# A change to a kernel

A Trainium2 kernel in Tile. Each change is traced through the code before it is run; then its result is given, and at the end why.

## The inputs

From the reference program:

~~~python
D_MODEL = 1024
BATCH = 1
SEQ = 256
DEPTH = 1
MIX_WIDTH = D_MODEL
SGU_GROUPS = 4
SGU_CH = D_MODEL // 8
SGU_WIDTH = SGU_GROUPS * SGU_CH
CHUNK = 128
DIFF_HEADS = 4
DIFF_QK_DIM = D_MODEL // 16
DIFF_V_DIM = 2 * DIFF_QK_DIM
DIFF_QK_WIDTH = DIFF_HEADS * 2 * DIFF_QK_DIM
DIFF_WIDTH = DIFF_HEADS * DIFF_V_DIM
Q_BLOCK = 128
IN_WIDTH = 2 * SGU_WIDTH + 2 * DIFF_QK_WIDTH + DIFF_WIDTH
MEM_LEN = 256
MEM_HEADS = 4
MEM_HEAD_DIM = D_MODEL // MEM_HEADS
MEM_WIDTH = MEM_HEADS * MEM_HEAD_DIM
N_GROUPS = 4
EXPERTS_PER_GROUP = 8
N_EXPERTS = N_GROUPS * EXPERTS_PER_GROUP
TOP_K = 2
D_EXPERT = D_MODEL // 2
EXPERT_BLOCK = 128
RMS_EPS = 1e-6
LN_EPS = 1e-5
DEPTH_2 = 2
N_A_LAYERS = (DEPTH_2 + 1) // 2
N_B_LAYERS = DEPTH_2 - N_A_LAYERS
HEAD_DIM = 64
MEM_WIDTH_2 = MEM_HEADS * HEAD_DIM
PRIMARY_WIDTH = D_MODEL - MEM_WIDTH_2
B_HEADS = PRIMARY_WIDTH // HEAD_DIM
CONV_CH = PRIMARY_WIDTH
CONV_WIDTH = 31
D_FF = 256 * ((8 * D_MODEL // 3 + 255) // 256)
MOBA_BLOCK = 256
def setup_inputs(seed=0):
    out = dict(first_inputs(seed))
    for name, value in second_inputs(seed + 1).items():
        if name != "x":
            out[name + "_2"] = value
    return out
def setup_inputs(seed=0):
    import zlib
    import numpy as np
    out = dict(_drawn_inputs(seed))
    spreads = {}
    factors = {'sgu_ln_b': 4.055,
     'lambda_k1': 4.47,
     'lambda_q2': 4.519,
     'norm_xq': 2.751,
     'norm_mem': 3.775,
     'b_router_group': 18.62,
     'b_router_expert': 7.278,
     'ffn1_norm_g_2': 8.0,
     'mix_norm_g_2': 8.0,
     'mem_norm_g_2': 8.0,
     'mem_q_norm_g_2': 8.0,
     'mem_k_norm_g_2': 8.0,
     'ffn2_norm_g_2': 8.0,
     'a_dw_bias_2': 33.752,
     'a_ln_g_2': 64.0,
     'a_ln_b_2': 64.0,
     'kv_norm_g_2': 36.081,
     'k_norm_g_2': 33.023,
     'b_q_norm_g_2': 40.185}
    for name, (base, spread) in spreads.items():
        noise = np.random.default_rng([zlib.crc32(name.encode()), seed]).standard_normal(out[name].shape)
        drawn = base * np.exp(spread * noise) if base else spread * noise
        out[name] = __import__('jax').numpy.asarray(drawn.astype(out[name].dtype))
    for name, factor in factors.items():
        out[name] = (out[name] * factor).astype(out[name].dtype)
    return out
~~~

## The kernel

This version passes the check below. Parts that the changes do not touch are left out, as marked.

~~~python
import math
from contextlib import ExitStack
import concourse.bass as bass
import concourse.tile as tile
from concourse import mybir
from concourse._compat import with_exitstack
from concourse.masks import make_identity
F32 = mybir.dt.float32
F32R = mybir.dt.float32r
I32 = mybir.dt.int32
AF = mybir.ActivationFunctionType
ALU = mybir.AluOpType
AX = mybir.AxisListType
PSUM = bass.MemoryType.PSUM
P = 128
D = 1024
S = 256
NEG = -1.0e30
PIECES = 4
HALF = "half"
_MAGIC = 1.5 * 2.0**23
_FREQ = [1.0 / 500000.0 ** (i / 8.0) for i in range(8)]
def _parts(x, n, bits):
    out = []
    for _ in range(n):
        m, e = math.frexp(x)
        v = math.ldexp(round(math.ldexp(m, bits)), e - bits)
        out.append(v)
        x -= v
    return out
_TURN = _parts(1.0 / (2.0 * math.pi), 4, 11)
_ROWS = [
# ... lines 33 to 37 left out
class K:
    def __init__(self, ctx, tc, a, out):
        self.tc, self.nc, self.a, self.out = tc, tc.nc, a, out
        nc = self.nc
        E = ctx.enter_context
        self.const = E(tc.tile_pool(name="const", bufs=1))
        self.small = E(tc.tile_pool(name="small", bufs=4))
        self.xs = E(tc.tile_pool(name="xs", bufs=4))
        self.rings = [(E(tc.tile_pool(name="ring", bufs=3)), 3)]
        self.ps = E(tc.tile_pool(name="ps", bufs=4, space=PSUM))
        self.ring2 = E(ExitStack())
        self.sp = None
        self.n = self.turn = 0
        self.ident = self.const.tile([P, P], F32, name="ident")
        make_identity(nc, self.ident)
        self.ones = self.const.tile([P, P], F32, name="ones")
        nc.gpsimd.memset(self.ones, 1.0)
        self.mhalf = self.const.tile([P, 16], F32, name="mhalf")
        nc.gpsimd.memset(self.mhalf, -0.5)
        self.X = self.const.tile([P, 2, D], F32, name="X")
    def name(self, s):
        self.n += 1
        return f"{s}_{self.n}"
    def mm(self, out, l, r, start, stop):
        self.nc.tensor.matmul(out, l, r, start=start, stop=stop, skip_group_check=True)
    def bank(self, tag="mm"):
        return self.ps.tile([P, 512], F32, tag=tag, name=self.name(tag), bufs=4)
    def rsqrt(self, out, in_, scale, eps, w):
        nc = self.nc
        t = self.small.tile([P, 16], F32, tag="rsq", name=self.name("rsq"))
        nc.vector.tensor_scalar(t[: in_.shape[0], :w], in_, scale, eps, op0=ALU.mult, op1=ALU.add)
        nc.gpsimd.tensor_tensor(out=out, in0=t[: in_.shape[0], :w], in1=self.mhalf[: in_.shape[0], :w], op=ALU.pow)
    def first_rows(self):
        nc, a = self.nc, self.a
        g0 = self.const.tile([16, P], F32, name="g0")
        for i, nm in enumerate(("norm_mix", "norm_mem")):
            nc.sync.dma_start(g0[8 * i : 8 * i + 8, :], a[nm].rearrange("a (r p) -> (a r) p", p=P))
        self.G0 = self.const.tile([P, 16], F32, name="G0")
        t = self.bank()
        nc.tensor.transpose(t[:, :16], g0, self.ident[:16, :16])
        nc.vector.tensor_copy(self.G0, t[:, :16])
    def rows_to_partitions(self):
        nc, a = self.nc, self.a
        g1 = self.const.tile([P, P], F32, name="g1")
        g2 = self.const.tile([32, P], F32, name="g2")
        nc.gpsimd.memset(g1, 0.0)
        nc.gpsimd.memset(g2, 0.0)
        for tile_, rows in ((g1, _ROWS), (g2, _ROWS2)):
            for nm, r, n in rows:
                src = a[nm]
                if len(src.shape) == 2:
                    src = src.rearrange("a d -> (a d)")
                nc.scalar.dma_start(tile_[r : r + n, :], src.rearrange("(r p) -> r p", p=P))
        rows = [a[nm][l : l + 1, :] for l in range(2) for nm in ("mem_q_norm_g_2", "mem_k_norm_g_2")]
        rows += [a["k_norm_g_2"].rearrange("(o d) -> o d", o=1), a["b_q_norm_g_2"]]
        for i, r in enumerate(rows):
            for h in range(2):
                nc.scalar.dma_start(g2[18 + i : 19 + i, h * 64 : h * 64 + 64], r)
        self.G = self.const.tile([P, P], F32, name="G")
        self.G2 = self.const.tile([P, 32], F32, name="G2")
# ... lines 98 to 101 left out
        nc.vector.tensor_copy(self.G2, t[:, P : P + 32])
        self.grow = {nm: r for nm, r, _ in _ROWS}
    def load(self, src, pieces=1):
        n = src.shape[1]
        v = self.raw().rearrange("p (a b) -> p a b", a=n)
        for i in range(pieces):
            c = slice(i * n // pieces, (i + 1) * n // pieces)
            self.nc.sync.dma_start(v[:, c], src[:, c])
        return v
    def raw(self):
        order = [r for r, n in self.rings for _ in range(n)]
        self.turn += 1
        return order[self.turn % len(order)].tile([P, 2048], F32, tag="raw", name=self.name("raw"))
    def split(self, v):
        nc = self.nc
        k, n = v.shape[1], v.shape[2]
        hi = self.sp.tile([P, 2048], F32R, tag="hi", name=self.name("hi"))
        lo = self.sp.tile([P, 2048], F32R, tag="lo", name=self.name("lo"))
        v = v.rearrange("p a b -> p (a b)")
        for i in range(PIECES):
            c = slice(i * 2048 // PIECES, (i + 1) * 2048 // PIECES)
            nc.scalar.activation(hi[:, c], v[:, c], AF.Copy)
            nc.vector.tensor_tensor(out=lo[:, c], in0=v[:, c], in1=hi.bitcast(F32)[:, c], op=ALU.subtract)
        return hi.rearrange("p (a b) -> p a b", a=k), lo.rearrange("p (a b) -> p a b", a=k)
    def wcols(self, w, c0, n=256, pieces=1):
        self.wcols_last = self.split(self.load(w[:, c0 : c0 + n].rearrange("(k p) n -> p k n", p=P), pieces))
        return self.wcols_last
    def wrows(self, w, r0, c0=0, n=1024):
        kk = 2048 // n
        return self.split(self.load(w[r0 : r0 + kk * P, c0 : c0 + n].rearrange("(k p) n -> p k n", p=P)))
    def xpair(self):
        return tuple(self.xs.tile([P, 8, S], F32R, tag="x", name=self.name("x")) for _ in range(2))
    def hilo(self, hi, lo, src, scale=None):
        nc = self.nc
        if scale is None:
            h = nc.scalar.activation(hi, src, AF.Copy)
            l = nc.vector.tensor_tensor(out=lo, in0=src, in1=hi.bitcast(F32), op=ALU.subtract)
        else:
            h = nc.scalar.activation(hi, src, AF.Copy, scale=scale)
            l = nc.vector.scalar_tensor_tensor(out=lo, in0=src, scalar=scale, in1=hi.bitcast(F32), op0=ALU.mult, op1=ALU.subtract)
        return h.ins, l.ins
    def xT(self, X, outs, part=range(4)):
        nc = self.nc
        for k2 in part:
            b = self.bank()
            for kk in range(2):
                for t in range(2):
                    k = 2 * k2 + kk
                    nc.tensor.transpose(b[:, kk * S + t * P : kk * S + (t + 1) * P], X[:, t, k * P : (k + 1) * P], self.ident)
            for kk in range(2):
                k = 2 * k2 + kk
                for (h, l), g in outs:
                    self.behind = self.hilo(h[:, k, :], l[:, k, :], b[:, kk * S : (kk + 1) * S], g[:, k : k + 1])
    def gain(self, nm, l=0):
        r = self.grow[nm] + 8 * l
        return self.G[:, r : r + 8]
    def stats(self, X, behind=None):
        nc = self.nc
        if behind is not None:
            with self.tc.issue_after(behind[0]):
                return self.stats(X)
        ss = self.small.tile([P, 2], F32, tag="ss", name=self.name("ss"))
        rs = self.small.tile([P, 2], F32, tag="rs", name=self.name("rs"))
        for t in range(2):
            junk = self.small.tile([P, D], F32, tag="junk", name=self.name("junk"), bufs=1)
            nc.scalar.activation(junk, X[:, t, :], AF.Square, accum_out=ss[:, t : t + 1])
        self.rsqrt(rs, ss, 1.0 / D, 1e-6, 2)
        return rs
    def tokens_to_rows(self, rs):
        nc = self.nc
        b = self.bank()
        for t in range(2):
            dg = self.small.tile([P, P], F32, tag="diag", name=self.name("diag"), bufs=2)
            nc.vector.tensor_scalar(dg, self.ident, rs[:, t : t + 1], None, op0=ALU.mult)
            self.mm(b[:, t * P : (t + 1) * P], self.ones, dg, True, True)
        o = self.small.tile([P, S], F32, tag="rsb", name=self.name("rsb"), bufs=2)
        nc.scalar.activation(o, b[:, :S], AF.Copy)
        return o
    def proj_T(self, bank, w, x, js=(0, 1), k_outer=False, more=None):
        (wh, wl), (xh, xl) = w, x
        ks = range(8)
        order = [(k, j) for k in ks for j in js] if k_outer else [(k, j) for j in js for k in ks]
        for n, (k, j) in enumerate(order):
            if n == 4 and more is not None:
                more()
            o = bank[:, j * S : (j + 1) * S]
            c = slice(j * P, (j + 1) * P)
            self.mm(o, wh[:, k, c], xh[:, k, :], k == 0 and (j == 0 or not k_outer), False)
            self.mm(o, wh[:, k, c], xl[:, k, :], False, False)
            self.mm(o, wl[:, k, c], xh[:, k, :], False, k == 7)
    def wtok(self, w, c0):
        return [self.wrows(w, 512 * kk, c0, 512) for kk in range(2)]
    def tok512(self, w, c0, x, tag="mm", pre=None, more=None):
        banks = [[self.bank(tag)] for _ in range(2)]
        for kk in range(2):
            if kk and more is not None:
                more()
            self.proj_tok(banks, pre[kk] if pre else self.wrows(w, 512 * kk, c0, 512), x, 4 * kk, 4, kk == 0, kk == 1)
        return [b[0] for b in banks]
    def proj_tok(self, banks, w, x, k0, nk, first, last, width=512, halves=None, ts=(0, 1)):
        (wh, wl), (xh, xl) = w, x
        for hf in range(len(banks[0])) if halves is None else halves:
            c = slice(hf * width, (hf + 1) * width)
            for t in ts:
                ts_ = slice(t * P, (t + 1) * P)
                o = banks[t][hf][:, :width]
                for k in range(nk):
                    self.mm(o, xh[:, k0 + k, ts_], wh[:, k, c], first and k == 0, False)
                    self.mm(o, xh[:, k0 + k, ts_], wl[:, k, c], False, False)
                    self.mm(o, xl[:, k0 + k, ts_], wh[:, k, c], False, last and k == nk - 1)
    def add_ring(self, name, n, side=None):
        pool = self.ring2.enter_context(self.tc.tile_pool(name=name, bufs=n, side=side, reuse_waits="tile"))
        self.rings.append((pool, n))
    def out_proj(self, w, x, order=(0, 1, 2, 3), ahead=None):
        nc = self.nc
        banks = [[self.bank("acc") for _ in range(2)] for _ in range(2)]
# ... lines 218 to 222 left out
        if ahead is not None:
            ahead()
        def add(hf):
            for t in range(2):
                o = self.X[:, t, hf * 512 : (hf + 1) * 512]
                nc.vector.tensor_tensor(out=o, in0=banks[t][hf], in1=o, op=ALU.add)
        yield from self.last(banks, wt, x, 2 * order[3], 2, add)
    def last(self, banks, w, x, k0, nk, add):
        self.proj_tok(banks, w, x, k0, nk, False, True, halves=(0,))
        add(0)
        self.proj_tok(banks, w, x, k0, nk, False, True, halves=(1,), ts=(0,))
        yield HALF
        self.proj_tok(banks, w, x, k0, nk, False, True, halves=(1,), ts=(1,))
        add(1)
    def turn_over(self, gen, outs):
        for v in gen:
            if v is HALF:
                self.xT(self.X, outs, range(2))
        return lambda: self.xT(self.X, outs, range(2, 4))
def softmax_rows(k, src, n, scale, pool, tag, sum_out=None):
    nc = k.nc
    mx = k.small.tile([P, 4], F32, tag="smx", name=k.name("smx"))
    nc.vector.tensor_reduce(out=mx[:, 0:1], in_=src, axis=AX.X, op=ALU.max)
    if isinstance(scale, float):
        nc.vector.tensor_scalar(mx[:, 1:2], mx[:, 0:1], -scale, None, op0=ALU.mult)
    else:
        nc.vector.tensor_scalar(mx[:, 1:2], mx[:, 0:1], scale, -1.0, op0=ALU.mult, op1=ALU.mult)
    e = pool.tile([P, S], F32, tag=tag, name=k.name(tag))
    nc.scalar.activation(e[:, :n], src, AF.Exp, bias=mx[:, 1:2], scale=scale, accum_out=mx[:, 2:3])
    nc.vector.reciprocal(mx[:, 3:4], mx[:, 2:3])
    return e, mx[:, 3:4]
def step(*gens):
    for g in gens:
        next(g, None)
def drain(*gens):
    for g in gens:
        for _ in g:
            pass
class First:
    def __init__(self, k, ctx):
        self.k = k
        E, tc = ctx.enter_context, k.tc
        k.sp = E(tc.tile_pool(name="split1", bufs=2))
        self.wb = E(tc.tile_pool(name="mixb", bufs=1))
        self.w2 = E(tc.tile_pool(name="mix2", bufs=2))
        k.rings.append((E(tc.tile_pool(name="ring1", bufs=1)), 1))
    def tmp(self, nm, *shape):
        return self.w2.tile([P, *shape], F32, tag="w2k", name=self.k.name(nm), bufs=4)
    def constants(self, w1):
        k, nc, a = self.k, self.k.nc, self.k.a
        bias = w1.tile([P, 4, S], F32, name="alibi")
# ... lines 274 to 280 left out
        self.lng = w1.tile([P, 512], F32, name="lng")
        self.lnb = w1.tile([P, 512], F32, name="lnb")
        self.sgb = w1.tile([P, 4, P], F32, name="sgb")
# ... lines 284 to 286 left out
        self.sw = w1.tile([P, 4, P], F32, name="sw")
# ... lines 288 to 290 left out
        self.lq = w1.tile([1, 4, 64], F32, name="lq")
        for i, nm in enumerate(("lambda_q1", "lambda_k1", "lambda_q2", "lambda_k2")):
            nc.scalar.dma_start(self.lq[:, i, :], a[nm])
        k.rows_to_partitions()
    def lam(self, w1):
        k, nc, lq = self.k, self.k.nc, self.lq
        lm = w1.tile([1, 8], F32, name="lm")
        lp = w1.tile([1, 2, 64], F32, name="lp")
# ... lines 299 to 306 left out
        self.nlam = w1.tile([P, 1], F32, name="nlam")
        nc.vector.tensor_copy(self.nlam, b[:, 0:1])
    def head(self, h):
        k, nc, w2 = self.k, self.k.nc, self.w2
# ... lines 311 to 316 left out
        s = w2.tile([P, 2, 3 * P], F32, tag="ds", name=k.name("ds"))
        st = k.small.tile([P, 4, 2, 2], F32, tag="dst", name=k.name("dst"))
# ... lines 319 to 336 left out
        pT = w2.tile([P, 3, P], F32, tag="pT", name=k.name("pT"))
# ... lines 338 to 344 left out
        o = w2.tile([P, 2, P], F32, tag="do", name=k.name("do"))
# ... lines 346 to 355 left out
    def memory(self, m, mrs):
# ... lines 357 to 359 left out
        self.mkT = self.wb.tile([P, 8, S], F32, name="mkT")
        self.mv = self.wb.tile([P, 2, D], F32, name="mv")
# ... lines 362 to 370 left out
        for hf in range(2):
# ... lines 372 to 405 left out
    def run(self, sec):
        k, nc, a, tc = self.k, self.k.nc, self.k.a, self.k.tc
        X, w2 = k.X, self.w2
        w_in = a["w_in"][0]
        pool = tc.tile_pool(name="mixa", bufs=1, side="right")
        w1 = pool.__enter__()
        x = k.xpair()
        k.xT(X, [(x, k.G0[:, 0:8])])
        uT = w1.tile([P, 4, S], F32, name="uT")
        banks = [k.bank() for _ in range(2)]
        k.proj_T(banks[0], k.wcols(w_in, 0, pieces=4), x, k_outer=True)
        rs = k.stats(X)
        k.proj_T(banks[1], k.wcols(w_in, 256), x, (0,))
        rsb = k.tokens_to_rows(rs)
        rsb2 = rsb[:, None, :].broadcast_to([P, 2, S])
        self.rs8 = k.small.tile([P, 2], F32, tag="rs8", name="rs8")
# ... lines 422 to 429 left out
        vn = w1.tile([P, 2, 512], F32, name="vn")
        for t in range(2):
            v, sq = self.tmp("gv", 4, P), self.tmp("gsq", 4, P)
            st = k.small.tile([P, 16], F32, tag="gst", name=k.name("gst"))
# ... lines 434 to 445 left out
        M = k.load(a["mem"][0].rearrange("(t p) d -> p t d", p=P))
        self.qT = w1.tile([P, 4, S], F32, name="qT")
        self.kT = w1.tile([P, 4, S], F32, name="kT")
# ... lines 449 to 459 left out
        self.val = w1.tile([P, 2, 512], F32, name="val")
# ... lines 461 to 467 left out
        at = {2 * h + d: [] for h in range(4) for d in (0, 2, 3, 5)}
        for h in range(4):
            for d in (0, 2, 3, 5):
                at.setdefault(2 * h + d, []).append(heads[h])
        for i in range(12):
            step(*at.get(i, []))
            step(mem)
            if i == 1:
                wt = k.bank()
                swT = w1.tile([P, 4, P], F32, name="swT")
# ... lines 478 to 480 left out
            if i in (3, 5):
                g2 = (i - 3) // 2
                b = k.bank()
                for gg in range(2):
                    for t in range(2):
                        g = 2 * g2 + gg
                        k.mm(b[:, gg * S + t * P : gg * S + (t + 1) * P], vn[:, t, g * P : (g + 1) * P], swT[:, g, :], True, True)
                sg = self.tmp("sg", 2, 2, P)
                nc.vector.tensor_tensor(out=sg, in0=b.rearrange("p (g t c) -> p g t c", g=2, t=2),
# ... lines 490 to 494 left out
        drain(k.out_proj(a["w_out"][0], cat))
        pool.__exit__(None, None, None)
        k.add_ring("ring2", 4, "right")
        other = sec.mem_kv(0, w2)
# ... lines 499 to 503 left out
        def query(h):
            b = k.bank()
            k.proj_T(b, k.wcols(a["w_q_mem"][0], 256 * h), x, k_outer=h == 0)
            q = self.tmp("mq", 2, S)
            nc.scalar.activation(q, b.rearrange("p (a b) -> p a b", a=2), AF.Copy)
            heads.append(self.mem_head(h, q, rs16, "acc" if h < 2 else "mm"))
        rs = k.stats(X)
        rs16 = k.small.tile([P, 2], F32, tag="rs16", name="rs16")
# ... lines 512 to 526 left out
        step(out, heads[3])
        drain(out)
C = 64
class Moe:
    def __init__(self, k):
        self.k = k
    def route(self, w1, other):
        k, nc, a = self.k, self.k.nc, self.k.a
        X = k.X
        rev = w1.tile([P, 36], F32, name="rev")
        nc.gpsimd.iota(rev[:, :4], pattern=[[-1, 4]], base=4, channel_multiplier=0, allow_small_or_imprecise_dtypes=True)
        nc.gpsimd.iota(rev[:, 4:], pattern=[[-1, 32]], base=32, channel_multiplier=0, allow_small_or_imprecise_dtypes=True)
        self.iota = k.const.tile([P, P], F32, name="iota")
        nc.gpsimd.iota(self.iota, pattern=[[1, P]], base=0, channel_multiplier=0, allow_small_or_imprecise_dtypes=True)
        up = w1.tile([P, P], F32, name="up")
        nc.gpsimd.affine_select(out=up, in_=k.ones, pattern=[[1, P]], base=0, channel_multiplier=-1, compare_op=ALU.is_gt, fill=0.0)
        wr = w1.tile([P, 8, 36], F32, name="wr")
        nc.gpsimd.dma_start(wr[:, :, :4], a["w_router_group"][0].rearrange("(k p) n -> p k n", p=P))
        nc.gpsimd.dma_start(wr[:, :, 4:], a["w_router_expert"][0].rearrange("(k p) n -> p k n", p=P))
        br = w1.tile([P, 36], F32, name="br")
# ... lines 547 to 565 left out
        L = w1.tile([P, 2, 36], F32, name="L")
# ... lines 567 to 574 left out
        def bc(v, *shape):
            return v.broadcast_to([P, *shape])
        def first_max(x, n, mx, oh, rv):
            nc.vector.tensor_reduce(out=mx, in_=x, axis=AX.X, op=ALU.max)
            tt(out=oh, in0=x, in1=bc(mx[:, :, None], 2, n), op=ALU.is_equal)
            tt(out=oh, in0=oh, in1=bc(rv[:, None, :], 2, n), op=ALU.mult)
            nc.vector.tensor_reduce(out=f, in_=oh, axis=AX.X, op=ALU.max)
            tt(out=oh, in0=oh, in1=bc(f[:, :, None], 2, n), op=ALU.is_equal)
        def vec(nm, *shape):
            return w1.tile([P, *shape], F32, name=nm)
# ... lines 585 to 603 left out
        rb = k.bank()
        k.mm(rb[:, 0:32], up, A[:, 0, :], True, True)
        k.mm(rb[:, 32:64], k.ones, A[:, 0, :], False, False)
        k.mm(rb[:, 32:64], up, A[:, 1, :], False, True)
        k.mm(rb[:, 64:96], k.ones, A[:, 0, :], False, False)
        k.mm(rb[:, 64:96], k.ones, A[:, 1, :], False, True)
        self.slot = k.const.tile([P, 2, 32], F32, name="r_slot")
        nc.vector.scalar_tensor_tensor(out=self.slot, in0=rb[:, :64].rearrange("p (t e) -> p t e", t=2), scalar=1.0, in1=A,
# ... lines 612 to 615 left out
        self.most = k.const.tile([P, 1], I32, name="most")
# ... lines 617 to 625 left out
        self.W = k.const.tile([P, 2, 32], F32, name="r_W")
        tt(out=self.W, in0=o1, in1=o2, op=ALU.add)
    def onehot(self, w2, slot, n, j0=0):
        k, nc = self.k, self.k.nc
        c = S // n if n > 1 else P
        oh = w2.tile([P, 2, S], F32R, tag="oh", name=k.name("oh"))[:, :, : n * c]
        for t in range(2):
            nc.vector.tensor_tensor(out=oh[:, t, :].rearrange("p (e j) -> p e j", e=n), in0=slot[:, t, :, None].broadcast_to([P, n, c]),
                                    in1=self.iota[:, None, :c].broadcast_to([P, n, c]), op=ALU.is_equal)
        return oh
    def gather(self, w2, oh):
        k, nc = self.k, self.k.nc
        g = k.gain("norm_ffn")
        n = oh.shape[2]
        xg = w2.tile([P, 8, S], F32, tag="xg", name=k.name("xg"))[:, :, :n]
        for k2 in range(4):
            b = k.bank()
            for kk in range(2):
                i = 2 * k2 + kk
                for t in range(2):
                    for j, tx in enumerate((self.th, self.tl)):
                        k.mm(b[:, kk * n : (kk + 1) * n], tx[:, t, i * P : (i + 1) * P], oh[:, t, :], t == 0 and j == 0, t == 1 and j == 1)
            i = 2 * k2
            nc.vector.tensor_tensor(out=xg[:, i : i + 2, :], in0=b[:, : 2 * n].rearrange("p (a b) -> p a b", a=2),
                                    in1=g[:, i : i + 2][:, :, None].broadcast_to([P, 2, n]), op=ALU.mult)
        return xg
    def scatter_side(self, w2, oh, W):
        k, nc = self.k, self.k.nc
        b = k.bank()
        ohf = oh.bitcast(F32)
        for t in range(2):
            nc.tensor.transpose(b[:, t * P : (t + 1) * P], ohf[:, t, :], k.ident)
        n = W.shape[2]
        for t in range(2):
            k.mm(b[:, S : S + n], ohf[:, t, :], W[:, t, :], t == 0, t == 1)
        ohT = w2.tile([P, S], F32R, tag="ohT", name=k.name("ohT"))
        ws = w2.tile([P, 1], F32, tag="ws", name=k.name("ws"))
        nc.scalar.activation(ohT, b[:, :S], AF.Copy)
        for j in range(n):
            p = slice(j * (P // n), (j + 1) * (P // n))
            nc.vector.tensor_copy(ws[p, :], b[p, S + j : S + j + 1])
        return ohT, ws
    def hidden(self, w2, gb, ub):
        k, nc = self.k, self.k.nc
        h = w2.tile([P, 512], F32, tag="mh", name=k.name("mh"))
        nc.scalar.activation(h, gb, AF.Silu)
        nc.vector.tensor_tensor(out=h, in0=h, in1=ub, op=ALU.mult)
        return h
    def hidden_T(self, w2, h):
        k, nc = self.k, self.k.nc
        hb = k.bank()
        for f in range(4):
            nc.tensor.transpose(hb[:, f * P : (f + 1) * P], h[:, f * P : (f + 1) * P], k.ident)
        hT = w2.tile([P, 4, P], F32, tag="mhT", name=k.name("mhT"))
        nc.scalar.activation(hT, hb.rearrange("p (f s) -> p f s", f=4), AF.Copy)
        return hT
    def combine(self, w2, y, ohT, ws):
        k, nc = self.k, self.k.nc
        yh = w2.tile([P, D], F32R, tag="yh", name=k.name("yh"))
        yl = w2.tile([P, D], F32R, tag="yl", name=k.name("yl"))
        for hf in range(2):
            c = slice(hf * 512, (hf + 1) * 512)
            k.hilo(yh[:, c], yl[:, c], y[hf], ws)
        def go(halves=(0, 1)):
            for hf in halves:
                c = slice(hf * 512, (hf + 1) * 512)
                for t in range(2):
                    b = k.bank("acc")
                    k.mm(b, ohT[:, t * P : (t + 1) * P], yh[:, c], True, False)
                    k.mm(b, ohT[:, t * P : (t + 1) * P], yl[:, c], False, True)
                    nc.vector.tensor_tensor(out=k.X[:, t, c], in0=b, in1=k.X[:, t, c], op=ALU.add)
        return go
    def load(self, w, half, rows, pool=None):
        src = w[half * rows * P : (half + 1) * rows * P, :].rearrange("(k p) n -> p k n", p=P)
        if pool is None:
            return self.k.load(src)
        t = self.k.xs.tile([P, 8, S], F32, tag="x", name=self.k.name("oraw"))
        v = t.rearrange("p a b -> p (a b)").rearrange("p (a b) -> p a b", a=rows)
        self.k.nc.sync.dma_start(v, src)
        return v
    def pair(self, w2, e, xg, side, pending):
        k, nc, a = self.k, self.k.nc, self.k.a
        o = (e % 4) * C
        banks = []
        for nm in ("w_gate", "w_up"):
            b = k.bank()
            for half in range(2):
                w = [self.load(a[nm][0, e + j], half, 4) for j in range(2)]
                for i in range(4):
                    kk = 4 * half + i
                    for j in range(2):
                        k.mm(b[j * C : (j + 1) * C, :], xg[:, kk, o + j * C : o + (j + 1) * C], w[j][:, i, :], kk == 0, kk == 7)
            banks.append(b)
        h = self.hidden(w2, *banks)
        if pending is not None:
            pending()
        hT = self.hidden_T(w2, h)
        y = [k.bank("acc") for _ in range(2)]
        for hf in range(2):
            w = [k.load(a["w_down"][0, e + j, :, hf * 512 : (hf + 1) * 512].rearrange("(k p) n -> p k n", p=P)) for j in range(2)]
            for f in range(4):
                for j in range(2):
                    k.mm(y[hf][j * C : (j + 1) * C, :], hT[:, f, j * C : (j + 1) * C], w[j][:, f, :], f == 0, f == 3)
        return self.combine(w2, y, *side)
    def overflow(self, w2):
        k, nc, a, tc = self.k, self.k.nc, self.k.a, self.k.tc
        most = nc.values_load(self.most[0:1, 0:1], min_val=0, max_val=S)
        with tc.If(most > C):
            with tc.For_i(0, 32, 1) as e:
                se = w2.tile([P, 2, 1], F32, tag="se", name=k.name("se"))
                we = w2.tile([P, 2, 1], F32, tag="we", name=k.name("we"))
                nc.vector.tensor_copy(se, self.slot[:, :, bass.ds(e, 1)])
                nc.vector.tensor_copy(we, self.W[:, :, bass.ds(e, 1)])
                for r in range(2):
                    nc.vector.tensor_scalar(se, se, -float(C if r == 0 else P), None, op0=ALU.add)
                    oh = self.onehot(w2, se, 1)
                    xg = self.gather(w2, oh)
                    ohT, ws = self.scatter_side(w2, oh, we)
                    banks = []
                    for nm in ("w_gate", "w_up"):
                        b = k.bank()
                        for half in range(2):
                            w = self.load(a[nm][0, bass.ds(e, 1)].rearrange("o k n -> (o k) n"), half, 4)
                            for i in range(4):
                                k.mm(b, xg[:, 4 * half + i, :], w[:, i, :], half + i == 0, half + i == 4)
                        banks.append(b)
                    hT = self.hidden_T(w2, self.hidden(w2, *banks))
                    y = [k.bank("acc") for _ in range(2)]
                    for half in range(2):
                        w = self.load(a["w_down"][0, bass.ds(e, 1)].rearrange("o k n -> (o k) n"), half, 2)
                        for i in range(2):
                            for hf in range(2):
                                k.mm(y[hf], hT[:, 2 * half + i, :], w[:, i, hf * 512 : (hf + 1) * 512], half + i == 0, half + i == 2)
                    self.combine(w2, y, ohT, ws)()
    def run(self):
        k, nc, tc = self.k, self.k.nc, self.k.tc
        with ExitStack() as ctx:
            w2 = ctx.enter_context(tc.tile_pool(name="moe2", bufs=2, reuse_waits="tile"))
            k.rings.append((ctx.enter_context(tc.tile_pool(name="ring3", bufs=4, reuse_waits="tile")), 4))
            pending = None
            for q in range(8):
                oh = self.onehot(w2, self.slot[:, :, 4 * q : 4 * q + 4], 4)
                xg = self.gather(w2, oh)
                for p in range(2):
                    e = 4 * q + 2 * p
                    side = self.scatter_side(w2, oh[:, :, p * P : (p + 1) * P], self.W[:, :, e : e + 2])
                    pending = self.pair(w2, e, xg, side, pending)
                if q == 2:
                    pending()
                    pending = None
                    self.overflow(w2)
        del k.rings[1:]
        k.ring2.close()
        return pending
class Ffn:
    def __init__(self, k, w2, wg, wu, wd):
        self.k, self.w2, self.w = k, w2, (wg, wu, wd)
        self.pre = None
    def ahead(self):
        self.pre = [self.k.wcols(w, 0) for w in self.w[:2]]
    def run(self, x, more, stats, ahead=None):
        k, w2, nc = self.k, self.w2, self.k.nc
# ... lines 788 to 790 left out
        xh, xl = x
        def products(o, ws, kk, j, i, start):
            f = slice(j * P, (j + 1) * P)
            wh, wl = ws[i]
            k.mm(o, wh[:, kk, f], xh[:, kk, :], start, False)
            k.mm(o, wh[:, kk, f], xl[:, kk, :], False, False)
            k.mm(o, wl[:, kk, f], xh[:, kk, :], False, kk == 7)
        def gate_up(ws, j):
            b = k.bank()
            for i in range(2):
                for kk in range(8):
                    products(b[:, i * S : (i + 1) * S], ws, kk, j, i, kk == 0)
            return b
        def weights(c):
            return [k.wcols(w, 256 * c) for w in (wg, wu)]
        def hidden(banks):
            hh = w2.tile([P, 2, S], F32R, tag="hh", name=k.name("hh"))
            hl = w2.tile([P, 2, S], F32R, tag="hl", name=k.name("hl"))
            for j in range(2):
                g = w2.tile([P, S], F32, tag="g", name=k.name("g"), bufs=3)
                nc.vector.tensor_tensor(out=g, in0=banks[j][:, :S], in1=rsb, op=ALU.mult)
                nc.scalar.activation(g, g, AF.Silu)
                nc.vector.tensor_tensor(out=g, in0=g, in1=banks[j][:, S:], op=ALU.mult)
                k.hilo(hh[:, j, :], hl[:, j, :], g)
            return hh, hl
        def down(c, h):
            k.proj_tok(acc, k.wrows(wd, 256 * c), h, 0, 2, c == 0, False)
        def add(hf):
            for t in range(2):
                o = k.X[:, t, hf * 512 : (hf + 1) * 512]
                nc.vector.scalar_tensor_tensor(out=o, in0=acc[t][hf], scalar=half[:, t : t + 1], in1=o, op0=ALU.mult, op1=ALU.add)
        ws = self.pre or weights(0)
        b0 = [k.bank() for _ in range(2)]
        for kk in range(8):
            if kk == 2:
                more()
            for j in range(2):
                for i in range(2):
                    products(b0[j][:, i * S : (i + 1) * S], ws, kk, j, i, kk == 0 and i == 0)
        ws = weights(1)
        rs = stats()
        half = k.small.tile([P, 2], F32, tag="half", name=k.name("half"))
        nc.vector.tensor_scalar(half, rs, 0.5, None, op0=ALU.mult)
        yield
        b1 = [gate_up(ws, 0)]
        rsb = k.tokens_to_rows(rs)
        h = hidden(b0)
        b1.append(gate_up(ws, 1))
        prev = hidden(b1)
        down(0, h)
        yield
        for c in range(2, nch):
            ws = weights(c)
            h = hidden([gate_up(ws, j) for j in range(2)])
            down(c - 1, prev)
            prev = h
            yield
        w = k.wrows(wd, 256 * (nch - 1))
        if ahead is not None:
            ahead()
        yield from k.last(acc, w, prev, 0, 2, add)
def head_norm(k, pool, v, src, scale):
    nc = k.nc
    n = v.shape[1]
    sq = pool.tile([P, n, 64], F32, tag=f"hsq{n}", name=k.name("hsq"))
    st = k.small.tile([P, 32], F32, tag="hst", name=k.name("hst"))
    nc.scalar.activation(sq.rearrange("p h d -> p (h d)"), src, AF.Square, scale=scale)
    nc.scalar.activation(v.rearrange("p h d -> p (h d)"), src, AF.Copy, scale=scale)
    nc.vector.tensor_reduce(out=st[:, :n], in_=sq, axis=AX.X, op=ALU.add)
    k.rsqrt(st[:, 16 : 16 + n], st[:, :n], 1.0 / 64, 1e-6, n)
    nc.vector.tensor_tensor(out=v, in0=v, in1=st[:, 16 : 16 + n][:, :, None].broadcast_to([P, n, 64]), op=ALU.mult)
class Second:
    def __init__(self, k):
        self.k = k
        self.kv = []
    def mem_kv(self, l, w2):
        k, nc, a, w1 = self.k, self.k.nc, self.k.a, self.k.const
        M = k.load(a["mem_2"][0].rearrange("(t p) d -> p t d", p=P))
# ... lines 869 to 876 left out
        kT = w1.tile([P, 2, S], F32, name=f"nkT{l}")
        v = w1.tile([P, 2, S], F32, name=f"nv{l}")
        gg = w1.tile([P, 1], F32, name=f"ngg{l}")
        nc.vector.tensor_tensor(out=gg, in0=k.G2[:, 18 + 2 * l : 19 + 2 * l], in1=k.G2[:, 19 + 2 * l : 20 + 2 * l], op=ALU.mult)
        kk = w2.tile([P, 2, 4, 64], F32, tag="nk", name=k.name("nk"), bufs=1)
# ... lines 882 to 889 left out
        nc.scalar.activation(kT, pt.rearrange("p (i t) -> p i t", i=2), AF.Copy, scale=gg)
        self.kv.append((kT, v))
    def mem_attention(self, l, banks, rs, cat):
        k, nc, w2 = self.k, self.k.nc, self.w2
        kT, v = self.kv[l]
        q = w2.tile([P, 2, 4, 64], F32, tag="nk", name=k.name("nq"), bufs=1)
# ... lines 896 to 902 left out
        qT = w2.tile([P, 2, S], F32, tag="nqT", name=k.name("nqT"), bufs=1)
        nc.scalar.activation(qT, pt.rearrange("p (i t) -> p i t", i=2), AF.Copy)
        yield
        for i in range(2):
# ... lines 907 to 914 left out
            for j in range(2):
# ... lines 916 to 919 left out
                pT = w2.tile([P, 2, S], F32, tag="npT", name=k.name("npT"))
# ... lines 921 to 930 left out
    def softmax(self, src, n):
        e, rc = softmax_rows(self.k, src, n, 0.125, self.w2, "ne")
        self.k.nc.vector.tensor_scalar(e[:, :n], e[:, :n], rc, None, op0=ALU.mult)
        return e
    def conv_weights(self, c1):
        k, nc, a = self.k, self.k.nc, self.k.a
        src = a["a_dw_kernel_2"][0].rearrange("w o c -> w (o c)")
        self.wc = c1.tile([P, 6, 32], F32, name="wc")
        self.mask = c1.tile([P, 32], F32, name="cmask")
        nc.vector.tensor_reduce(out=self.mask, in_=k.ident.rearrange("p (s c) -> p c s", s=4), axis=AX.X, op=ALU.add)
        for half in range(2):
# ... lines 942 to 951 left out
    def conv(self, c1, x, more, cat, pre):
        k, nc, a = self.k, self.k.nc, self.k.a
        w_in = a["a_w_in_2"][0]
        h = c1.tile([P, 6, 288], F32, name="ch")
        y = c1.tile([P, 6, S], F32, name="cy")
# ... lines 957 to 959 left out
        def shifted(i0):
            h4 = c1.tile([P, 2, 4, 284], F32, tag="ch4", name=k.name("ch4"), bufs=2)
            for s in range(4):
                for b in range(4):
                    nc.scalar.dma_start(h4[32 * s : 32 * s + 32, :, b, :], h[32 * b : 32 * b + 32, i0 : i0 + 2, s : s + 284])
            h4s[i0], h4s[i0 + 1] = h4[:, 0], h4[:, 1]
        def taps(i):
            w = c1.tile([P, 4, 8, 32], F32, tag="wst", name=k.name("wst"), bufs=2)
            nc.gpsimd.tensor_tensor(out=w.rearrange("p g j c -> p (g j) c"), in0=self.wc[:, i, :, None].broadcast_to([P, 32, 32]),
                                    in1=self.mask[:, None, :].broadcast_to([P, 32, 32]), op=ALU.mult)
            return w
        def conv_pe(i, w):
            bk = k.bank()
            for j in range(8):
                for b in range(4):
                    k.mm(bk[32 * b : 32 * b + 32, :S], w[:, b, j, :], h4s[i][:, b, 4 * j : 4 * j + S], j == 0, j == 7)
            nc.scalar.activation(y[:, i, :], bk[:, :S], AF.Identity, bias=k.G2[:, i : i + 1])
        def glu(c, ba, bg):
            g = c1.tile([P, 2, S], F32, tag="cg", name=k.name("cg"))
            u = c1.tile([P, 2, S], F32, tag="cu", name=k.name("cu"))
            nc.vector.tensor_tensor(out=g, in0=bg.rearrange("p (a b) -> p a b", a=2), in1=rsb2, op=ALU.mult)
            nc.scalar.activation(g, g, AF.Sigmoid)
            nc.vector.tensor_tensor(out=u, in0=ba.rearrange("p (a b) -> p a b", a=2), in1=rsb2, op=ALU.mult)
            nc.vector.tensor_tensor(out=h[:, 2 * c : 2 * c + 2, 30:286], in0=u, in1=g, op=ALU.mult)
            shifted(2 * c)
# ... lines 985 to 1011 left out
        mean = c1.tile([P, S], F32, name="cmean")
# ... lines 1013 to 1022 left out
        rv = k.small.tile([P, 2], F32, tag="rs", name="crs")
# ... lines 1024 to 1031 left out
    def rope_tables(self, w1):
        k, nc, a = self.k, self.k.nc, self.k.a
        pi = w1.tile([P, 2], I32, name="pos_i")
        for t in range(2):
            nc.scalar.dma_start(pi[:, t : t + 1], a["positions_2"][0:1, t * P : (t + 1) * P].rearrange("o p -> p o"))
        gr = w1.tile([P, 2, 16], F32, name="rope_g")
        nc.scalar.dma_start(gr[:, 0, :], a["k_norm_g_2"].rearrange("(o d) -> o d", o=1)[:, :16].broadcast_to([P, 16]))
        nc.scalar.dma_start(gr[:, 1, :], a["b_q_norm_g_2"][:, :16].broadcast_to([P, 16]))
        fr = w1.tile([P, 8], F32, name="freq")
# ... lines 1041 to 1043 left out
        for i in range(2):
            g = w1.tile([P, 1], F32, name=f"rope_pg{i}")
# ... lines 1046 to 1051 left out
        pf = w1.tile([P, 2], F32, name="pos_f")
        nc.gpsimd.tensor_copy(pf, pi)
        ang = w1.tile([P, 2, 8], F32, name="ang")
        tt(out=ang, in0=pf[:, :, None].broadcast_to([P, 2, 8]), in1=fr[:, None, :].broadcast_to([P, 2, 8]), op=ALU.mult)
        ah = w1.tile([P, 2, 8], F32R, name="ang_h")
        al = w1.tile([P, 2, 8], F32, name="ang_l")
# ... lines 1058 to 1060 left out
        p = w1.tile([P, n, 16], F32, name="turn_p")
        r = w1.tile([P, n, 16], F32, name="turn_r")
# ... lines 1063 to 1069 left out
        f = w1.tile([P, 2, 16], F32, name="turns")
        q = w1.tile([P, 2, 16], F32, name="turns_r")
# ... lines 1072 to 1077 left out
        sc = w1.tile([P, 2, 2, 8], F32, name="sincos")
        nc.scalar.activation(sc.rearrange("p i t f -> p i (t f)"), f, AF.Sin, scale=6.283185)
        yield
        self.tab = w1.tile([P, 2, 2, 2, 2, 8], F32, name="rope_tab")
# ... lines 1082 to 1086 left out
    def rope(self, w1, v, t, which):
        k, nc = self.k, self.k.nc
        n = v.shape[1]
        r = w1.tile([P, 2, n, 16], F32, tag=f"rope{n}", name=k.name("rope"), bufs=2)
        tt = nc.vector.tensor_tensor
        for j in range(2):
            tb = self.tab[:, which, j, t].rearrange("p a f -> p (a f)")
            tt(out=r[:, j], in0=v[:, :, :16], in1=tb[:, None, :].broadcast_to([P, n, 16]), op=ALU.mult)
        tt(out=v[:, :, 0:8], in0=r[:, 1, :, 0:8], in1=r[:, 0, :, 8:16], op=ALU.subtract)
        tt(out=v[:, :, 8:16], in0=r[:, 1, :, 8:16], in1=r[:, 0, :, 0:8], op=ALU.add)
    def heads(self, w1, banks, h0, rs, which, dst):
# ... lines 1098 to 1100 left out
        for t in range(2):
            v = w1.tile([P, n, 64], F32, tag=f"bk{n}", name=k.name("bk"), bufs=2)
# ... lines 1103 to 1112 left out
    def keys(self, w1, x, rs):
        k, a = self.k, self.k.a
        self.kT = w1.tile([P, 6, S], F32, name="bkT")
        g1 = self.heads(w1, k.tok512(a["w_kv_2"], 0, x), 0, rs, 0, self.kT)
        step(g1)
        banks = [[k.bank()] for _ in range(2)]
        k.proj_tok(banks, k.wcols(a["w_kv_2"], 512), x, 0, 8, True, True, 256)
        g2 = self.heads(w1, [b[0][:, :S] for b in banks], 8, rs, 0, self.kT)
        step(g2)
        yield
        yield
        drain(g1, g2)
    def values(self, w1, x, rs):
        k, nc, a = self.k, self.k.nc, self.k.a
        self.v = w1.tile([P, 2, 768], F32, name="bv")
# ... lines 1128 to 1139 left out
    def head_pair(self, w1, i, cat):
# ... lines 1141 to 1154 left out
        for j in range(2):
# ... lines 1156 to 1159 left out
            pT = w1.tile([P, 3 * P], F32, tag="bpT", name=k.name("bpT"), bufs=3)
# ... lines 1161 to 1170 left out
    def attention(self, w1, x, more, xk, rsk, w_o, pre, ahead):
        k, nc, a = self.k, self.k.nc, self.k.a
        w = a["b_w_in_2"][0]
        self.qT = w1.tile([P, 6, S], F32, name="bqT")
# ... lines 1175 to 1200 left out
    def run(self, pending):
        k, nc, a, tc = self.k, self.k.nc, self.k.a, self.k.tc
        X = k.X
        with ExitStack() as ctx:
            E = ctx.enter_context
            k.sp = E(tc.tile_pool(name="split2", bufs=3, reuse_waits="tile"))
            w1 = E(tc.tile_pool(name="sec1", bufs=1, reuse_waits="tile"))
            self.w2 = w2 = E(tc.tile_pool(name="sec2", bufs=2, reuse_waits="tile"))
            F = {(n, l): Ffn(k, w2, *(a[f"ffn{n}_w_{m}_2"][l] for m in ("gate", "up", "down"))) for n in (1, 2) for l in (0, 1)}
            fg = w1.tile([P, 8], F32, name="fg")
# ... lines 1211 to 1218 left out
            def both():
                r1 = k.stats(X, k.behind)
                with tc.issue_after(k.behind[1]):
                    for t in range(2):
                        nc.vector.scalar_tensor_tensor(out=X[:, t, :], in0=X[:, t, :], scalar=r1[:, t : t + 1], in1=fgr, op0=ALU.mult, op1=ALU.mult)
                rs = k.stats(X)
                nc.vector.tensor_tensor(out=rs, in0=rs, in1=r1, op=ALU.mult)
                return rs
            def stats():
                return k.stats(X, k.behind)
            pre = []
            with tc.tile_pool(name="conv1", bufs=1, reuse_waits="tile") as c1:
# ... lines 1231 to 1242 left out
            b1 = E(tc.tile_pool(name="sec1b", bufs=1, reuse_waits="tile"))
# ... lines 1244 to 1246 left out
            self.identr = b1.tile([P, P], F32R, name="identr")
            nc.scalar.activation(self.identr, k.ident, AF.Copy)
            m = b1.tile([P, P], F32, name="maskf")
            self.maskr = b1.tile([P, P], F32R, name="maskr")
# ... lines 1251 to 1258 left out
            def shared():
                rsk.append(k.stats(X, k.behind))
                return rsk[0]
# ... lines 1262 to 1272 left out
            more = k.turn_over(out, [(x, k.gain("ffn2_norm_g_2", 1))])
            def store(hf):
                c = slice(hf * 512, (hf + 1) * 512)
                for t in range(2):
                    nc.sync.dma_start(k.out[0, t * P : (t + 1) * P, c], X[:, t, c])
# ... lines 1278 to 1281 left out
@with_exitstack
def body(ctx, tc, a, out):
    k = K(ctx, tc, a, out)
    nc = tc.nc
# ... lines 1286 to 1296 left out
def kernel(**inputs):
# ... lines 1298 to 1302 left out
    for name, v in inputs.items():
        v = np.ascontiguousarray(v)
        arrays[f"in_{name}_dram"] = v
        aps[name] = nc.dram_tensor(f"in_{name}_dram", v.shape, mybir.dt.from_np(v.dtype), kind="ExternalInput").ap()
    out = nc.dram_tensor("out_0_dram", (1, S, D), F32, kind="ExternalOutput").ap()
# ... lines 1308 to 1312 left out
~~~

## The check

Each version is built for the chip and then run in the instruction-level simulator with its race detector on. The run must end, and the outputs must be finite and agree with the reference within bounds. A version can fail by a data race, a semaphore race, a deadlock, NaN or inf, wrong values, a read of memory that it has not written, or a refusal by the build. The simulator fills memory that was never written with NaN and refuses most reads of bytes that still belong to an earlier tile. Tile gives a tile its slot at its first write; tiles of one tag take their slots in the order in which the code first writes them, while other ready work may be reordered; a deadlock over slots is found when the kernel is built.

## Change 1, to the kernel above

~~~diff
--- before.py
+++ after.py
@@ -1,5 +1,6 @@
 import math
 from contextlib import ExitStack
+from itertools import chain
 import concourse.bass as bass
 import concourse.tile as tile
 from concourse import mybir
@@ -527,6 +528,7 @@
         step(out, heads[3])
         drain(out)
 C = 64
+RING3 = 4
 class Moe:
     def __init__(self, k):
         self.k = k
@@ -703,14 +705,23 @@
         v = t.rearrange("p a b -> p (a b)").rearrange("p (a b) -> p a b", a=rows)
         self.k.nc.sync.dma_start(v, src)
         return v
-    def pair(self, w2, e, xg, side, pending):
-        k, nc, a = self.k, self.k.nc, self.k.a
+    def weights(self, e):
+        a = self.k.a
+        for nm in ("w_gate", "w_up"):
+            for half in range(2):
+                for j in range(2):
+                    yield self.load(a[nm][0, e + j], half, 4)
+        for hf in range(2):
+            for j in range(2):
+                yield self.k.load(a["w_down"][0, e + j, :, hf * 512 : (hf + 1) * 512].rearrange("(k p) n -> p k n", p=P))
+    def pair(self, w2, e, xg, side, pending, ws):
+        k = self.k
         o = (e % 4) * C
         banks = []
-        for nm in ("w_gate", "w_up"):
+        for _ in range(2):
             b = k.bank()
             for half in range(2):
-                w = [self.load(a[nm][0, e + j], half, 4) for j in range(2)]
+                w = [next(ws), next(ws)]
                 for i in range(4):
                     kk = 4 * half + i
                     for j in range(2):
@@ -722,7 +733,7 @@
         hT = self.hidden_T(w2, h)
         y = [k.bank("acc") for _ in range(2)]
         for hf in range(2):
-            w = [k.load(a["w_down"][0, e + j, :, hf * 512 : (hf + 1) * 512].rearrange("(k p) n -> p k n", p=P)) for j in range(2)]
+            w = [next(ws), next(ws)]
             for f in range(4):
                 for j in range(2):
                     k.mm(y[hf][j * C : (j + 1) * C, :], hT[:, f, j * C : (j + 1) * C], w[j][:, f, :], f == 0, f == 3)
@@ -760,20 +771,22 @@
     def run(self):
         k, nc, tc = self.k, self.k.nc, self.k.tc
         with ExitStack() as ctx:
+            k.rings.append((ctx.enter_context(tc.tile_pool(name="ring3", bufs=RING3, reuse_waits="tile")), RING3))
             w2 = ctx.enter_context(tc.tile_pool(name="moe2", bufs=2, reuse_waits="tile"))
-            k.rings.append((ctx.enter_context(tc.tile_pool(name="ring3", bufs=4, reuse_waits="tile")), 4))
             pending = None
+            pre = []
+            ahead = self.weights(0)
+            for _ in range(min(12, sum(n for _, n in k.rings))):
+                pre.append(next(ahead))
+            self.overflow(w2)
             for q in range(8):
                 oh = self.onehot(w2, self.slot[:, :, 4 * q : 4 * q + 4], 4)
                 xg = self.gather(w2, oh)
                 for p in range(2):
                     e = 4 * q + 2 * p
                     side = self.scatter_side(w2, oh[:, :, p * P : (p + 1) * P], self.W[:, :, e : e + 2])
-                    pending = self.pair(w2, e, xg, side, pending)
-                if q == 2:
-                    pending()
-                    pending = None
-                    self.overflow(w2)
+                    ws = chain(pre, ahead) if e == 0 else self.weights(e)
+                    pending = self.pair(w2, e, xg, side, pending, ws)
         del k.rings[1:]
         k.ring2.close()
         return pending
~~~

### Trace

1. Hunks in order.
 - `from itertools import chain` and `RING3 = 4`: names only.
 - `weights(self, e)`: a generator yielding 12 weight tiles, each from `self.load(..., half, 4)` or `self.k.load(...)`, all of tag `raw` in the ring pools.
 - `pair(..., ws)`: each weight pair comes from `[next(ws), next(ws)]` in place of a list of loads, for gate, up and down.
 - `run`: `ring3` is opened before `moe2` with the same `bufs=RING3`. Up to 12 tiles of `weights(0)` are drawn into `pre`. `self.overflow(w2)` moves from after `q == 2` to before the `q` loop. The `q == 2` block with `pending()` is gone. Expert pair 0 takes `chain(pre, ahead)` and the others take `self.weights(e)`.

2. Does the generator yield tiles in the order in which `pair` consumes them? The old code loaded, for each `nm` and `half`, `j` = 0 and 1. `weights` nests `nm`, `half`, `j`, so yields 0 to 3 are gate and 4 to 7 are up. Then it nests `hf`, `j`, giving yields 8 to 11. `pair` draws two per (bank, half), 4 x 2 = 8, then two per `hf`, 2 x 2 = 4, so 12 in total. The w_down slice `[0, e + j, :, hf * 512 : (hf + 1) * 512]` is unchanged. For e = 0, `chain(pre, ahead)` continues the same generator after its prefix, so no tile is skipped or repeated. For e = 2 a new generator loads lazily at each `next`, as before. Values and order agree.

3. Names: `a` is no longer bound in `pair`, and nothing left in it reads `a`; `nc` is likewise unused in the printed body. `chain` is imported. In `run`, `pre` and `ahead` are local. These close.

4. Pools: `ring3` enters the `ExitStack` before `moe2` and leaves after it, so closing stays last-in first-out. Sizes are unchanged: 4 slots of 2048 x 4 = 8192 bytes per partition. The space sum does not grow.

5. How many tiles does the prefetch take? `K.__init__` puts `ring` with 3 in `k.rings`; `First.run` calls `k.add_ring("ring2", 4, "right")`; `Moe.run` appends 4. `First.__init__` also appended `ring1` with 1, and the lines of `body` that remove it are left out. Without `ring1` the sum is 3 + 4 + 4 = 11 and `min(12, 11)` = 11. With it, the sum is 12 and the prefetch is 12. Either way the number of prefetched tiles equals the total number of ring slots.

6. Which slots do they occupy? `raw` builds `order = [r for r, n in self.rings for _ in range(n)]`, increments `self.turn` and takes `order[self.turn % len(order)]`. With 11 entries, 11 consecutive calls visit each residue once: 3 tiles in `ring`, 4 in `ring2`, 4 in `ring3`. Each pool receives exactly as many tiles as it has slots. Each tile is written at once by `self.nc.sync.dma_start(v[:, c], src[:, c])`, so each takes a slot at that write. Earlier holders of those slots are read by earlier code and can be released.

7. Who releases the prefetched tiles? Their only readers are the matmuls `k.mm(b[j * C : (j + 1) * C, :], xg[...], w[j][:, i, :], ...)` and the w_down matmuls inside `pair` for e = 0. That call is in the `q` loop, textually after `self.overflow(w2)`.

8. What does `overflow` need in between? Under `with tc.If(most > C)` and `tc.For_i(0, 32, 1)`, it runs `w = self.load(a[nm][0, bass.ds(e, 1)].rearrange("o k n -> (o k) n"), half, 4)`. In `self.load` the `pool` argument defaults to None, so `return self.k.load(src)` is taken and it goes to `self.raw()`: the same rings, not `xs`. Per expert and round this is 4 loads for gate and up plus 2 for down, so 2 x 6 = 12 raw tiles in the traced body. The first of them has the same residue as `pre[0]`, for instance `ring` slot 0 when the turn lines up. That pool's slots are all held by `pre` tiles whose readers have not been issued.

9. Could the scheduler run the e = 0 matmuls ahead of the conditional, which would free the slots? Those matmuls read `xg` of q = 0, made by `gather(w2, oh)` with tags `oh` and `xg`. `overflow` also writes tiles of tags `oh` and `xg`, earlier in the code, through `self.onehot(w2, se, 1)` and `self.gather(w2, oh)`. Tiles of one tag are first written in code order, so q = 0's `oh` and `xg` cannot get slots before overflow's. The banks of tag `mm` impose the same order. A conditional block is also scheduled as one unit, so outside work cannot be placed inside its body. The release therefore sits behind the block, and the block's load sits behind the release: a cycle.

10. Does it matter that `most > C` may be false at run time? Slots are allotted when the kernel is built, and the body of the `If` is traced whether or not the branch will be taken. So the cycle is present in every build, whatever the routing. With 11 prefetched, the twelfth tile, drawn from `ahead` inside `pair`, comes after overflow's tiles and is blocked as well, but it is not needed for the cycle.

11. Was the earlier placement free of this? There `pending()` and `overflow` came after pairs 0 to 10. Every weight tile loaded by then had its reading matmuls ahead of the block in the code, so each ring slot could be released before the body's first load. The difference is exactly the unread `pre` tiles.

12. Remaining places. The removed `pending()` ran `combine`'s adds into `k.X` before `overflow`; now overflow adds first and the pairs after it, a commuting sum apart from rounding. `gather` reads `self.th` and `self.tl`, which the changed lines do not write. `self.slot`, `self.W`, `self.iota` and `self.most` are written in `route`, whose caller is in the left-out `body`; the earlier first `onehot` read `slot` and `iota` at the same point. Those read by `overflow` are tiles with tracked dependencies, so moving them earlier adds no unordered access. `pending` starts as None and `pair` tests it. No race appears.

13. Weighing: the values, names and space close. The one fault is the slot cycle: all ring slots are filled by tiles that are read only after `overflow`, while `overflow` must take ring slots itself. It is certain on every schedule and is met in the build. The forecast is a deadlock over slots.

Verdict before the run: it deadlocks (chance of passing: 3 in 100).

### Result

The version deadlocked.

~~~text
DeadlockException: Deadlock detected!
Tile raw_351_2804 (needed by I-2732, BassTileConditionalBlock from kernel.py::744) is waiting for a slot of tag 'raw' of pool 'ring2' (bufs=4); all of that tag's slots are held by raw_328_2696, raw_336_2712, raw_337_2714, raw_338_2716.
If the tiles on a line above must be live at the same time, raise bufs= for their tag or give some of them another tag.
  line 1321, in kernel: with tile.TileContext(nc) as tc:
~~~

## Trying a fix

Steps 6 to 8 found it: raw_328 and raw_336 to raw_338 are prefetched tiles filling ring2 (bufs=4), and raw_351 is overflow's first load. The repair tried here is to leave overflow ring slots that no unread prefetched tile holds, and send its loads there.

~~~diff
--- before.py
+++ after.py
@@ -777,7 +777,11 @@
             pre = []
             ahead = self.weights(0)
+            rings, spare = k.rings, k.rings[-1][0]
+            k.rings = rings[:-1] + [(spare, RING3 - 2)]
             for _ in range(min(12, sum(n for _, n in k.rings))):
                 pre.append(next(ahead))
+            k.rings = [(spare, 2)]
             self.overflow(w2)
+            k.rings = rings
             for q in range(8):
                 oh = self.onehot(w2, self.slot[:, :, 4 * q : 4 * q + 4], 4)
~~~

Nine of eleven slots are prefetched, two of them in ring3; overflow alternates through the other two, and each of its weight tiles is read before the next load. After the block, every ring holds a free slot or one whose reader comes earlier. Space is unchanged and the list is restored before `del k.rings[1:]`. The remaining risk is a second fault from prefetched DMAs outstanding across the conditional or from the earlier overflow, which seems moderate. Chance of passing: 80 in 100.

The patched version deadlocked.

~~~text
DeadlockException: Deadlock detected!
Tile raw_423_3150 (needed by I-3151, InstDMACopy from kernel.py::110) is waiting for a slot of tag 'raw' of pool 'ring' (bufs=3); all of that tag's slots are held by raw_334_2708, raw_335_2710, raw_336_2712.
Tile raw_349_2800 (needed by I-2728, BassTileConditionalBlock from kernel.py::744) is waiting for a slot of tag 'raw' of pool 'ring3' (bufs=4); only 2 of that tag's slots are held (by raw_332_2704, raw_333_2706), but this control-flow block can't start until as many are free as its body uses.
Tile raw_411_3097 (needed by I-3098, InstDMACopy from kernel.py::110) is waiting for a slot of tag 'raw' of pool 'ring2' (bufs=4); all of that tag's slots are held by raw_328_2696, raw_329_2698, raw_330_2700, raw_331_2702.
If the tiles on a line above must be live at the same time, raise bufs= for their tag or give some of them another tag.
[cut]
~~~

### A second try, on top of the first

The run shows that the cause was right and the patch fell short. raw_349 is again overflow's first load, now in ring3 (bufs=4), where the prefetch holds two slots, raw_332 and raw_333. The message says that the block cannot start until as many slots are free as its body uses. Reusing two slots in turn inside the body is therefore no help: with 2 x 6 = 12 loads sent to ring3, the body evidently counts on more than two. raw_411 in ring2 and raw_423 in ring wait on prefetched tiles whose readers come after the block. The printed message is cut after these lines. The prefetch must leave a whole pool empty; ring3 serves because it has just been opened. The prefetch keeps the three slots of ring and the four of ring2.

~~~diff
--- before.py
+++ after.py
@@ -777,9 +777,9 @@
             pre = []
             ahead = self.weights(0)
-            rings, spare = k.rings, k.rings[-1][0]
-            k.rings = rings[:-1] + [(spare, RING3 - 2)]
+            rings = k.rings
+            k.rings = rings[:-1]
             for _ in range(min(12, sum(n for _, n in k.rings))):
                 pre.append(next(ahead))
-            k.rings = [(spare, 2)]
+            k.rings = rings[-1:]
             self.overflow(w2)
             k.rings = rings
~~~

Seven tiles fill ring and ring2, and all four slots of ring3 stay free for the block, whose body cannot hold more than four there at once. Later loads of pair 0 find a ring3 slot, or a prefetched tile whose matmuls come earlier in the code. The same list is restored, and space does not grow. A shortage of another tag at the block, hidden by this one, or a fault in the simulator remains possible but seems unlikely. Chance of passing: 84 in 100.

The patched version passed the check.

The run confirms that four free `ring3` slots suffice for the block; the patch cures the fault for the check, but was not run on a chip. `pre` shrinks from 11 tiles to 7, and overflow rotates over 4 slots instead of 11. "The prefetch must leave a whole pool empty" is false as a rule: the message asks only for as many free slots as the body uses, and three was untried. The first try's "overflow alternates through the other two" is false as well: `(spare, 2)` only sets how often `order` in `raw` lists that pool, and the pool was still opened with `bufs=RING3`, so nothing held the body to two slots.

## Why change 1 failed

The rule comes from the messages: a load cannot get a slot while live tiles hold every slot of its tag in its pool, and a control-flow block cannot start until as many are free as its body uses. That count is not the number of loads, since twelve loads passed with four free slots. Nor does it shrink to what happens to be free: two free slots of four were too few, although each tile is read before the next load. Before the change, `overflow` ran after `q == 2`, when the readers of every loaded weight stood ahead of it.

On a chip. The build stops while the instructions are being ordered, so no program exists and nothing reaches a chip.

The trace in hindsight. Steps 7 to 9 decided it. Step 9's "scheduled as one unit" also bears on the first try, but no step drew the further point that the block needs all its slots free before it starts.

Step 11's "after pairs 0 to 10" is right only if pairs are named by `e`: through `q == 2` there are 3 x 2 = 6 pairs, with e = 0, 2, 4, 6, 8, 10, not eleven. Its conclusion holds.

Step 5 left 11 or 12 open because the removal of `ring1` is in left-out lines; the names 328 to 338 settle 11. Step 12's remark on the caller of `route` rests on left-out lines. The patched version passes, so the earlier place of `overflow` hid no second fault that the check sees.

To carry over. When loads are prefetched across a conditional block, list every load inside that block, through helper defaults too, and check that the unread prefetch leaves free as many slots as the block's body uses in each pool it draws on.
